# A change to a kernel

A Trainium2 kernel in Tile. Each change is traced through the code before it is run; then its result is given, and at the end why.

## The inputs

From the reference program:

~~~python
D_MODEL = 1024
BATCH = 1
SEQ = 1024
DEPTH = 1
SSM_WIDTH = D_MODEL // 2
SSM_GROUP = 16
SSM_GROUPS = SSM_WIDTH // SSM_GROUP
SSM_STATE = 64
N_HEADS = 8
HEAD_DIM = 64
ATTN_WIDTH = N_HEADS * HEAD_DIM
KV_DIM = HEAD_DIM
IDX_HEADS = 4
IDX_DIM = 64
INDEX_TOPK = 256
Q_BLOCK = 128
N_BRANCH = 2
D_FF = -(-8 * D_MODEL // (3 * 256)) * 256
RMS_EPS = 1e-6
DT_MIN = 1e-3
DT_MAX = 1e-1
IN_SIZES = (SSM_WIDTH, ATTN_WIDTH, KV_DIM, KV_DIM, IDX_HEADS * IDX_DIM, IDX_DIM, IDX_HEADS, N_BRANCH * D_MODEL)
IN_COLS = sum(IN_SIZES)
IN_SPLITS = tuple(int(s) for s in np.cumsum(IN_SIZES)[:-1])
DEPTH_2 = 2
SSD_HEAD_DIM = 64
SSD_WIDTH = D_MODEL
SSD_HEADS = SSD_WIDTH // SSD_HEAD_DIM
SSD_GROUPS = 4
SSD_STATE = 128
SSD_CONV = 4
SSD_CHUNK = 128
SSD_CONV_CH = SSD_WIDTH + 2 * SSD_GROUPS * SSD_STATE
DA_QK_DIM = 64
DA_V_DIM = 128
DA_HEADS = D_MODEL // DA_V_DIM
DA_QK_WIDTH = DA_HEADS * 2 * DA_QK_DIM
DA_WIDTH = DA_HEADS * DA_V_DIM
REL_BUCKETS = 32
REL_MAX_DIST = 128
def setup_inputs(seed=0):
    out = dict(first_inputs(seed))
    for name, value in second_inputs(seed + 1).items():
        if name != "x":
            out[name + "_2"] = value
    return out
def setup_inputs(seed=0):
    import zlib
    import numpy as np
    out = dict(_drawn_inputs(seed))
    spreads = {}
    factors = {'norm1_g': 3.127,
     'A_re': 8.0,
     'B_re': 3.105,
     'B_im': 3.172,
     'C_re': 3.15,
     'C_im': 3.205,
     'b_glu': 8.0,
     'q_norm_g': 8.0,
     'k_norm_g': 8.0,
     'idx_k_norm_g': 6.019}
    for name, (base, spread) in spreads.items():
        noise = np.random.default_rng([zlib.crc32(name.encode()), seed]).standard_normal(out[name].shape)
        drawn = base * np.exp(spread * noise) if base else spread * noise
        out[name] = __import__('jax').numpy.asarray(drawn.astype(out[name].dtype))
    for name, factor in factors.items():
        out[name] = (out[name] * factor).astype(out[name].dtype)
    return out
~~~

## The kernel

This version passes the check below. Parts that the changes do not touch are left out, as marked.

~~~python
import math
from contextlib import ExitStack
from itertools import chain
import concourse.bass as bass
import concourse.tile as tile
from concourse import mybir
F32 = mybir.dt.float32
F32R = mybir.dt.float32r
I32 = mybir.dt.int32
I16 = mybir.dt.int16
U16 = mybir.dt.uint16
BF16 = mybir.dt.bfloat16
# ... lines 13 to 15 left out
PSUM = bass.MemoryType.PSUM
DRAM = bass.MemoryType.DRAM
P = 128
T = 1024
D = 1024
NT = T // P
H2 = 512
EPS = 1e-6
NEG = -1.0e30
# ... lines 25 to 31 stand in the diff
FIRST = 0.63
AIM = 249
OUT = -2.0 ** 101
# ... lines 35 to 42 stand in the diff
    def __init__(self, nc, pool):
        self.nc, self.pool = nc, pool
        self.units, self.keys = [], {}
        self.wide, self.wide_pool, self.pair = {}, None, None
        self.raw, self.parts = {}, {}
        self.pos = 0
        self.limit = 1 << 30
    def add(self, key, w, r0, nk, c0, m):
        self.keys[key] = len(self.units)
        self.units.append((key, w, r0, nk, c0, m))
# ... lines 53 to 56 left out
        t = self.pool.tile([P, 8, P], F32, name="wraw", tag="wraw", bufs=2)
# ... lines 58 to 60 left out
    def split(self, i):
# ... lines 62 to 64 left out
        if key in self.wide and self.wide_pool is None:
# ... lines 66 to 68 left out
        if key in self.wide:
# ... lines 70 to 73 left out
            self.nc.scalar.activation(hi, t, AF.Copy)
# ... lines 75 to 77 left out
        hi = self.pool.tile([P, 8, P], F32R, name="whi", tag="whi", bufs=2)
        lo = self.pool.tile([P, 8, P], F32R, name="wlo", tag="wlo", bufs=2)
        self.nc.scalar.activation(hi[:, :nk, :m], t[:, :nk, :m], AF.Copy)
# ... lines 81 to 108 left out
class Seven:
# ... lines 110 to 124 left out
        self.slot = -1
# ... lines 126 to 128 left out
    def load(self):
        while len(self.raws) < len(self.groups):
# ... lines 131 to 134 left out
            if self.second(g) and self.raw_pool is None:
# ... lines 136 to 141 left out
                    t = self.wp.tile([P, 8, P], F32, name="wraw", tag="wraw", bufs=2)
                self.nc.sync.dma_start(t, w[:, c0 + i * P:c0 + (i + 1) * P].rearrange("(k p) m -> p k m", p=P))
                ts += [t[:, 0:4], t[:, 4:8]]
            self.raws.append(ts)
# ... lines 146 to 157 left out
    def split(self, v, p):
        if isinstance(p, tuple) and p[2]:
            self.w.append(self.kept.pop((v, p[:2])))
# ... lines 161 to 170 left out
        if p == 4:
            self.nc.scalar.activation(hi, a[3], AF.Copy, scale=-1.0)
# ... lines 173 to 176 left out
        self.w.append((hi, lo))
# ... lines 178 to 195 left out
        for _ in range(n):
# ... lines 197 to 218 left out
HALF = (slice(0, H2), slice(H2, T))
def drive(spine, *sides):
    live = [[g, r, 0.0] for g, r in sides]
    for _ in spine:
        for s in live:
            if s[0] is None:
                continue
            s[2] += 1.0
            while s[0] is not None and s[2] >= s[1]:
                s[2] -= s[1]
                if next(s[0], StopIteration) is StopIteration:
                    s[0] = None
    for s in live:
        if s[0] is not None:
            for _ in s[0]:
                pass
def part(g, n):
    for _ in range(n):
        if next(g, StopIteration) is StopIteration:
            return
        yield
# ... lines 240 to 246 stand in the diff
class Body:
    def __init__(self, tc, ctx, ins, out, general=False):
        self.tc, self.nc, self.ctx, self.I = tc, tc.nc, ctx, ins
        self.out, self.general = out[0], general
        self.cp = ctx.enter_context(tc.tile_pool(name="const", bufs=1))
        self.wp = ctx.enter_context(tc.tile_pool(name="w", bufs=1))
        self.pd = ctx.enter_context(tc.tile_pool(name="pd", bufs=3, space=PSUM))
        self.px = ctx.enter_context(tc.tile_pool(name="px", bufs=2, space=PSUM))
        self.po = ctx.enter_context(tc.tile_pool(name="po", bufs=1, space=PSUM))
        self.dram = ctx.enter_context(tc.tile_pool(name="dram", bufs=1, space=DRAM))
        self.ws = Weights(self.nc, self.wp)
        self.later = []
    def psd(self):
        return self.pd.tile([P, H2], F32, name="psd", tag="d")
    def psx(self):
        return self.px.tile([P, T], F32, name="psx", tag="x")
    def pso(self):
        return self.po.tile([P, 4, P], F32, name="po", tag="o")
    def mm(self, *a, **k):
        self.nc.tensor.matmul(*a, **k)
    def tr(self, out, in_, part=0):
        n = in_.shape[0]
        self.nc.tensor.transpose(out, in_, self.ident[part:part + n, part:part + n])
    def rsqrt(self, pool, out, ss, n, tag, eps=None):
# ... lines 271 to 274 left out
        if eps is None:
# ... lines 276 to 280 left out
        for _ in range(3):
# ... lines 282 to 286 left out
    def consts(self):
        nc, cp, I = self.nc, self.cp, self.I
        self.load_x(0)
        self.tables("natural_log_exp_and_others")
        self.ident = cp.tile([P, P], F32, name="ident")
        nc.gpsimd.memset(self.ident, 0.0)
        nc.gpsimd.affine_select(self.ident, self.ident, pattern=[[-1, P]], compare_op=ALU.not_equal,
# ... lines 294 to 307 left out
        tiles = [rows, rows2, rows3]
        self.col = {}
        def put(tile_, r, name, src, n):
# ... lines 311 to 315 left out
        put(rows3, 0, "norm1", v(I["norm1_g"][0]), 8)
        self.cols = [cp.tile([P, t.shape[0]], F32, name=f"cols{i}") for i, t in enumerate(tiles)]
        ps = self.psx()
        self.tr(ps[:, :8], rows3)
# ... lines 320 to 323 left out
        r = put(rows, 0, "norm2", v(I["norm2_g"][0]), 8)
        r = put(rows, r, "nw0", v(I["norm_w_2"][0]), 8)
        r = put(rows, r, "nw1", v(I["norm_w_2"][1]), 8)
        r = put(rows, r, "final", v(I["final_norm_w_2"]), 8)
        r = put(rows, r, "ssdn", v(I["ssd_norm_w_2"][0]), 8)
        r = put(rows, r, "conv_b", v(I["conv_b_2"][0]), 16)
        r = put(rows, r, "D", v(I["D_skip"][0]), 4)
        r = put(rows, r, "b_glu", v(I["b_glu"][0]), 4)
        r = put(rows, r, "hgn", v(I["hgrn_norm_w_2"][0]), 1)
        r = put(rows, r, "subln", v(I["subln_w_2"][0]), 1)
        for name, src in (("qn", "q_norm_g"), ("kn", "k_norm_g"), ("kin", "idx_k_norm_g")):
# ... lines 335 to 338 left out
        r = put(rows, r, "lb0", v(I["hgrn_lower_bounds_2"][0]), 16)
        nrow = put(rows, r, "lb1", v(I["hgrn_lower_bounds_2"][1]), 16)
        r = 0
        for k in range(4):
            r = put(rows2, r, f"cw{k}", v(I["conv_w_2"][0, k]), 16)
        r = put(rows2, r, "A_re", I["A_re"][0].rearrange("(a b) n -> a (b n)", b=2), 16)
        nrow2 = put(rows2, r, "A_im", I["A_im"][0].rearrange("(a b) n -> a (b n)", b=2), 16)
        def turn():
            for _ in range(CONSTS):
                yield
            ps = self.psx()
            self.tr(ps[:, :nrow], rows[:nrow])
            self.tr(ps[:, 512:512 + nrow2], rows2[:nrow2])
            nc.vector.tensor_copy(self.cols[0][:, :nrow], ps[:, :nrow])
            nc.vector.tensor_copy(self.cols[1][:, :nrow2], ps[:, 512:512 + nrow2])
        self.later.append(turn())
# ... lines 355 to 357 left out
    def go_on(self):
        self.later = [g for g in self.later if next(g, StopIteration) is not StopIteration]
    def dense_half(self, key, parts, h, xhi, xlo, evac):
        s = h if isinstance(h, slice) else HALF[h]
        ps = self.psd()[:, :s.stop - s.start]
        for pi, ((whi, wlo, nk, m), k0) in enumerate(parts):
            for k in range(nk):
                hi, lo = xhi[:, k0 + k, s], xlo[:, k0 + k, s]
                last = pi == len(parts) - 1 and k == nk - 1
                self.mm(ps[:m], whi[:, k, :m], hi, start=(pi == 0 and k == 0), stop=False)
                self.mm(ps[:m], whi[:, k, :m], lo, start=False, stop=False)
                self.mm(ps[:m], wlo[:, k, :m], hi, start=False, stop=last)
                if k % 4 == 3:
                    self.go_on()
                    if not last:
# ... lines 373 to 380 left out
    def dense_turned(self, keys, xhi, xlo, evac):
        for key in keys:
            whi, wlo, nk, _ = self.ws.get(key)
        for t in range(0, NT, 2):
            ps = self.psd()
            for i in range(2):
                s = slice((t + i) * P, (t + i + 1) * P)
# ... lines 388 to 404 left out
    def split2(self, hi, lo, src, scale=None):
        nc = self.nc
        if scale is None:
            nc.scalar.activation(hi, src, AF.Copy)
            nc.vector.tensor_sub(lo, src, hi.bitcast(F32))
        else:
            nc.scalar.activation(hi, src, AF.Copy, scale=scale)
            nc.vector.scalar_tensor_tensor(lo, src, scale, hi.bitcast(F32), op0=ALU.mult, op1=ALU.subtract)
    def load_split(self, hi, lo, src, scale=None):
        raw = lo.bitcast(F32)
        self.nc.scalar.dma_start(raw, src)
        self.split2(hi, lo, raw, scale)
class Block1(Body):
    def pool(self, name, side=None, **k):
        kw = {"name": name, "bufs": 1, "reuse_waits": "tile"}
        if side is not None:
            kw["side"] = side
        kw.update(k)
        return self.tc.tile_pool(**kw)
    def load_x(self, h):
        for i in range(4 * h, 4 * h + 4):
            t = self.xin.tile([P, D], F32, name="xt", tag="xt", bufs=NT)
            self.nc.sync.dma_start(t, self.I["x"][0][i * P:(i + 1) * P, :])
            self.xt.append(t)
    def norm_in(self, h, hhi, hlo):
        nc, xp = self.nc, self.xin
        xt = self.xt[4 * h:4 * h + 4]
        for i0 in range(0, 4, 2):
            ss = xp.tile([P, 2], F32, name="ss", tag="ss", bufs=4)
            rs = xp.tile([P, 2], F32, name="rs", tag="rs", bufs=4)
            for i in range(2):
                sq = xp.tile([P, D], BF16, name="sq", tag="sq", bufs=1)
                nc.scalar.activation(sq, xt[i0 + i], AF.Square, accum_out=ss[:, i:i + 1])
            self.rsqrt(xp, rs, ss, D, f"n{i0}")
            for i in range(2):
                x, r = xt[i0 + i], rs[:, i:i + 1]
                if SCALE[h][i0 + i] == "A":
                    nc.scalar.activation(x, x, AF.Copy, scale=r)
                else:
                    (nc.gpsimd if SCALE[h][i0 + i] == "P" else nc.vector).tensor_scalar(x, x, r, None, op0=ALU.mult)
        yield
        for k in range(0, 8, 2):
            ps = self.psx()
            for e in range(2):
                for i in range(4):
                    self.tr(ps[:, e * H2 + i * P:e * H2 + (i + 1) * P], xt[i][:, (k + e) * P:(k + e + 1) * P])
                self.split2(hhi[:, k + e, HALF[h]], hlo[:, k + e, HALF[h]], ps[:, HALF[e]], self.c("norm1", k + e))
            yield
    def k_norm(self, pool, kf, g, put, wait, v=None, vt=None, a=0):
        nc = self.nc
        r = slice(a, a + 64)
        sq = pool.tile([P, H2], F32, name="hsq", tag="hsq", bufs=1)[r]
# ... lines 457 to 462 stand in the diff
            nc.vector.tensor_copy(vt, px[:, :256])
        yield
        px = self.pso().rearrange("p a b -> p (a b)")
        for i in range(4):
            self.mm(px[:, i:i + 1], sq[:, i * P:(i + 1) * P], self.ones[r, 0:1], start=True, stop=True)
        rs = pool.tile([P, 4], F32, name="krs", tag="krs", bufs=2)
        self.rsqrt(pool, rs, px[:, 0:4], 64, "kr")
        for _ in range(wait):
            yield
        px = self.pso().rearrange("p a b -> p (a b)")
        for i in range(4):
            self.mm(px[r, i * P:(i + 1) * P], rs[:, i:i + 1].to_broadcast([P, 64]), self.ident, start=True, stop=True)
        nc.vector.scalar_tensor_tensor(kf, kf, g[r], px[r], op0=ALU.mult, op1=ALU.mult)
        put(kf)
    def stack(self, dst, src, a):
        nc = self.nc
        nc.scalar.activation(dst[a:a + 64], src, AF.Copy)
        nc.vector.tensor_sub(dst[64 - a:128 - a], src, dst[a:a + 64].bitcast(F32))
    def stack_swapped(self, dst, src, a, first):
        nc = self.nc
        nc.scalar.activation(dst[64 - a:128 - a], src, AF.Copy)
# ... lines 484 to 495 left out
    def s5_params(self, cp):
        nc, I = self.nc, self.I
        with self.pool("s5p", "left") as tp:
# ... lines 499 to 548 left out
            nc.vector.reciprocal(den, den)
# ... lines 550 to 561 left out
        nc.vector.tensor_reduce(self.mask16, self.ident.rearrange("p (a b) -> p b a", b=16), axis=AX.X, op=ALU.add)
    def s5_setup(self, pool, half):
        nc, I = self.nc, self.I
        G, g0 = 8, half * 8
        gs = slice(g0, g0 + G)
# ... lines 567 to 580 left out
        ps = self.psx()
        for o in range(2):
            for q in range(2):
                self.tr(ps[:, (o * 2 + q) * P:(o * 2 + q + 1) * P], craw[:, o, q])
        pv = ps[:, :512].rearrange("n (o a b p) -> n o a b p", o=2, a=G, b=2)
        for b in range(2):
            r = slice(b * 64, b * 64 + 64)
# ... lines 588 to 591 left out
        cfb = [self.cf[:, o, gs][:, :, None].to_broadcast([P, G, 16]) for o in range(2)]
# ... lines 593 to 595 left out
        for b in range(2):
            r = slice(b * 64, b * 64 + 64)
# ... lines 598 to 600 left out
        def pwb(o):
            return self.pw[:, o, gs][:, :, :, None].to_broadcast(sh)
        def ccb(o):
            return cc[:, o][:, :, None, :].to_broadcast(sh)
# ... lines 605 to 610 left out
        for _ in range(S5W[0]):
            yield
        psk = self.psx()
# ... lines 614 to 630 left out
        def prb(o):
            return self.pwr[:, o, gs][:, :, :, None].to_broadcast(sh)
        def btb(o):
            return bt[:, o][:, :, None, :].to_broadcast(sh)
# ... lines 635 to 640 left out
        for _ in range(S5W[1]):
            yield
        self.bpt = bpt = pool.tile([P, 2, G, P], F32, name="bpt", tag="C")
        for ri in range(2):
            ps = self.psx()
            for g in range(G):
                self.tr(ps[:, g * P:(g + 1) * P], bp[:, ri, g].rearrange("n j p -> n (j p)"))
            nc.scalar.activation(bpt[:, ri].rearrange("q g n -> q (g n)"), ps, AF.Copy)
            yield
    def s5_run(self, pool, half, ud, ys):
        nc = self.nc
        G, gs = 8, slice(half * 8, half * 8 + 8)
        U = pool.tile([P, 16, P], F32, name="U", tag="B0")
        for f in range(2):
            ut = pool.tile([P, T], F32, name="uT", tag="A")
            nc.sync.dma_start(ut, ud[half * 2 + f])
            ps = self.psx()
            for j in range(8):
                self.tr(ps[:, j * P:(j + 1) * P], ut[:, j::8])
            tm = pool.tile([P, 8, 8, 16], F32, name="tm", tag="ut")
            nc.scalar.activation(tm.rearrange("c g j p -> c j g p"),
                                 ps.rearrange("c (j g p) -> c j g p", j=8, g=8), AF.Copy)
            yield
            ps = self.psx()
            for g in range(8):
                self.tr(ps[:, g * P:(g + 1) * P], tm[:, g].rearrange("c j p -> c (j p)"))
            nc.scalar.activation(U[:, f * 8:(f + 1) * 8].rearrange("q g c -> q (g c)"), ps, AF.Copy)
# ... lines 668 to 670 left out
        for q in range(2):
            ps = self.psx()
            for g in range(4 * q, 4 * q + 4):
                for ri in range(2):
                    for b in range(2):
                        r = slice(b * 64, b * 64 + 64)
                        c0 = (ri * 4 + g % 4) * P
                        self.mm(ps[r, c0:c0 + P], self.bpt[:, ri, g, r], U[:, 2 * g + b], start=True, stop=True)
            nc.scalar.activation(S[:, :, 4 * q:4 * q + 4, 1:129],
                                 ps.rearrange("n (r g c) -> n r g c", r=2, g=4), AF.Copy)
# ... lines 681 to 688 left out
        def axpy(outr, outi, inr, ini, k, shape):
            wr = self.bw[:, 0, gs, k][:, :, None].to_broadcast(shape)
            wi = self.bw[:, 1, gs, k][:, :, None].to_broadcast(shape)
# ... lines 692 to 695 left out
            v.tensor_mul(t[0], inr, wr)
            g.tensor_tensor(t[2], inr, wi, op=ALU.mult)
            v.tensor_mul(t[1], ini, wi)
            g.tensor_tensor(t[3], ini, wr, op=ALU.mult)
            v.tensor_add(outr, outr, t[0])
            g.tensor_tensor(outi, outi, t[2], op=ALU.add)
            v.tensor_sub(outr, outr, t[1])
# ... lines 703 to 719 stand in the diff
            ps = self.psx()
            yb = pool.tile([P, 8, P], F32, name="yb", tag="ut")
            for b in range(2):
                r = slice(b * 64, b * 64 + 64)
                for gl in range(4):
                    g = f * 4 + gl
                    o = ps[:, b * H2 + gl * P:b * H2 + (gl + 1) * P]
# ... lines 727 to 734 left out
            ps = self.psx()
            for j in range(8):
                self.tr(ps[:, j * P:(j + 1) * P], yb[:, j])
            ys(half * 2 + f, ps.rearrange("f (j c) -> f j c", j=8))
            yield
    def idx_scores(self, pool, isc, off, qis, kis, wit, sums=None):
        nc = self.nc
        for i in range(2, NT):
            S = (i + 1) * P
            dst = isc[:, off[i]:off[i] + S]
            for hd in range(4):
                ps = self.psx()
# ... lines 747 to 756 left out
                elif hd == 3 and sums is not None:
                    nc.vector.scalar_tensor_tensor(dst, rl[:, :S], w, dst, op0=ALU.mult, op1=ALU.add,
                                                   accum_out=sums[:, 0, i - 2:i - 1])
                    sq = pool.tile([P, T], BF16, name="isq", tag="isq", bufs=1)
                    nc.scalar.activation(sq[:, :S], dst, AF.Square, accum_out=sums[:, 1, i - 2:i - 1])
# ... lines 762 to 767 left out
    def select_near(self, pool, isc, off, mb, moff, sums, tab):
        nc, v = self.nc, self.nc.vector
        nq = NT - 2
# ... lines 771 to 787 left out
        v.tensor_mul(step, pw, dev[:, None, :].to_broadcast([P, ROUNDS, nq]))
# ... lines 789 to 819 left out
        v.tensor_tensor(w8, w8, cnt[:, :, None].to_broadcast([P, nq, 8]), op=ALU.is_equal)
# ... lines 821 to 827 left out
        for q in range(nq):
# ... lines 829 to 835 left out
            last = 0.0
            for n0, c0 in enumerate(range(0, S, H2)):
# ... lines 838 to 840 left out
                v.tensor_tensor_scan(rk[:, :n], e, e, last, op0=ALU.add, op1=ALU.max)
                v.scalar_tensor_tensor(e, rk[:, :n], d[:, q:q + 1], e, op0=ALU.is_le, op1=ALU.mult,
                                       accum_out=ties[:, n0, q:q + 1])
                last = rk[:, n - 1:n]
            v.tensor_tensor(gt, gt, eq, op=ALU.add)
            nc.scalar.activation(dst, gt, AF.Identity, scale=-NEG, bias=neg[:, 0:1])
# ... lines 847 to 851 left out
    def select(self, pool, isc, off, mb, moff):
        nc, v = self.nc, self.nc.vector
        nq, nd = NT - 2, SEL_DVE
# ... lines 855 to 868 left out
        for q in range(nq):
            s = slice(off[q + 2], off[q + 2] + (q + 3) * P)
            keys.append(hk[:, s])
            half.append(isc[:, s].bitcast(U16).rearrange("p (n h) -> p n h", h=2))
# ... lines 873 to 905 left out
        for q in range(nq):
            lo, up = temp(q, "rk"), temp(q, "eq")
            nc.scalar.activation(lo, half[q][:, :, 0], AF.Identity, scale=sg[:, 0, q:q + 1], bias=sg[:, 1, q:q + 1])
# ... lines 909 to 919 left out
        for q in range(nq):
# ... lines 921 to 928 left out
            last = 0.0
            for c0 in range(0, S, H2):
# ... lines 931 to 933 left out
                v.tensor_tensor_scan(rk[:, :n], e, e, last, op0=ALU.add, op1=ALU.max)
                v.scalar_tensor_tensor(e, rk[:, :n], cnt[:, q:q + 1], e, op0=ALU.is_le, op1=ALU.mult)
                last = rk[:, n - 1:n]
            v.tensor_tensor(gt, gt, eq, op=ALU.add)
            nc.scalar.activation(dst, gt, AF.Identity, scale=-NEG, bias=neg[:, 0:1])
            yield
    def attend(self, pool, qd, kst, vt, qrs, mb, moff, yatd):
        nc = self.nc
        def scores(hp, i):
            S = (i + 1) * P
            p = pool.tile([P, 2, T], F32, name="p", tag="p", bufs=2)
            sm = pool.tile([P, 8], F32, name="sm", tag="sm", bufs=4)
            for e in range(2):
                ps = self.psx()
                for v in range(2):
                    for c0 in range(0, S, H2):
                        n = max(256, min(H2, S - c0))
                        self.mm(ps[:, c0:c0 + n], qst[:, e, i * P:(i + 1) * P], kst[:, v, c0:c0 + n],
                                start=(v == 0), stop=(v == 1), skip_group_check=True)
# ... lines 953 to 965 stand in the diff
                n = min(4, i + 1 - t0)
                ps = self.psx()
                for t in range(n):
                    for e in range(2):
                        self.tr(ps[:, (t * 2 + e) * P:(t * 2 + e + 1) * P], p[:, e, (t0 + t) * P:(t0 + t + 1) * P])
                pt = pool.tile([P, 4, 2, P], F32, name="pt", tag="pt", bufs=2)
                dst = pt[:, :n].rearrange("s t e q -> s (t e q)")
                if t0 == 0:
                    nc.scalar.activation(dst, ps[:, :n * 256], AF.Copy)
                else:
# ... lines 976 to 996 stand in the diff
            nc.sync.dma_start(qf, qd[hp])
# ... lines 998 to 1004 stand in the diff
                yield
# ... lines 1006 to 1019 stand in the diff
        w_in = I["w_in"][0]
        order = [("ki", 1408, 68), ("qi0", 1152, 128), ("qi1", 1280, 128)]
        order += [(f"u{m}", m * P, P) for m in range(4)]
        order += [("kv", 1024, 128)]
        order += [(f"q{m}", 512 + m * P, P) for m in range(4)]
        gates = [(f"gs{m}", 1476 + m * P, P) for m in range(8)] + [(f"ga{m}", 2500 + m * P, P) for m in range(8)]
        for key, c0, m in order + gates[:GATES]:
# ... lines 1027 to 1052 left out
        self.prjq = self.esq.enter_context(self.pool("prjq", "left"))
        self.xin = self.esn.enter_context(self.pool("xin", "left"))
        self.xt = []
    def block1(self):
        nc, I, ws = self.nc, self.I, self.ws
# ... lines 1058 to 1060 left out
        for _ in part(norm, 3):
# ... lines 1062 to 1066 left out
        yatd = self.dram.tile([4, P, T], F32, name="yatd")
        outer, pp, esq, qp = self.outer, self.prj, self.esq, self.prjq
        kst = outer.tile([P, 2, T], F32R, name="kst")
        vt = outer.tile([P, NT, 64], F32, name="vt")
        qrs = outer.tile([P, 2, NT, 8], F32, name="qrs")
        wit = outer.tile([P, NT, 4], F32, name="wit")
        moff = [P * i * (i + 1) // 2 for i in range(NT + 1)]
        mb = outer.tile([P, moff[NT]], BF16, name="mb")
# ... lines 1075 to 1079 left out
        off = [0, 0] + [moff[i] - moff[2] for i in range(2, NT)]
# ... lines 1081 to 1084 left out
        qss = qp.tile([P, NT, 8], F32, name="qss")
        def ev_idx(key, h, ps):
            s = slice(h * H2, h * H2 + H2)
            if key == "ki":
                kf = qp.tile([P, H2], F32, name="kif", tag="qn", bufs=2)
                nc.scalar.activation(kf[0:68], ps[0:68], AF.Copy)
                def put(kn):
                    self.stack(kis[:, 0, s], kn, 0)
                    self.stack_swapped(kis[:, 1, s], kn, 0, kis[:, 0, s])
                def rest():
                    pw = self.pso().rearrange("p a b -> p (a b)")
                    for i in range(4):
                        self.tr(pw[:, i * 4:(i + 1) * 4], kf[64:68, i * P:(i + 1) * P], 64)
                    nc.vector.tensor_scalar(wit[:, 4 * h:4 * h + 4].rearrange("p a b -> p (a b)"), pw[:, :16], 0.0625,
                                            None, op0=ALU.mult)
                    yield from self.k_norm(qp, kf[0:64], self.c("kin"), put, WAIT[0])
                self.later.append(rest())
# ... lines 1102 to 1105 left out
        drive(self.dense_pair(["ki", "qi0"], hhi, hlo, ev_idx), (norm, TUNE[0]))
        self.esn.close()
        gqk = qp.tile([P, 1], F32, name="gqk")
        nc.vector.tensor_mul(gqk, self.c("qn"), self.c("kn"))
        kk = qp.tile([P, H2], F32, name="kk")
        self.s5_params(self.s5c)
        esi = ExitStack()
        isc = esi.enter_context(self.pool("isc", "left")).tile([P, moff[NT] - moff[2]], F32, name="isc")
        for _ in self.dense(["qi1"], hhi, hlo, ev_idx):
            pass
        sums = tab = None
        if not self.general:
            sums = qp.tile([P, 2, NT - 2], F32, name="sums")
            tab = qp.tile([P, I["search"].shape[1]], F32, name="tab")
            nc.sync.dma_start(tab, I["search"])
        scores = self.idx_scores(xp, isc, off, qis, kis, wit, sums)
        def ev_prj(key, h, ps):
            s = slice(h * H2, h * H2 + H2)
            if key[0] == "u":
                u = pp.tile([P, H2], F32, name="u", tag="ga", bufs=2)
                nc.scalar.activation(u, ps, AF.Copy)
                nc.sync.dma_start(ud[int(key[1:])][:, s], u)
            elif key == "kv":
# ... lines 1129 to 1135 stand in the diff
                    self.stack_swapped(kst[:, 1 - h, s], kn, a, kst[:, h, s])
                self.later.append(self.k_norm(qp, kf, gqk, put, WAIT[1], vf[64:128],
                                              vt[:, 4 * h:4 * h + 4].rearrange("p a b -> p (a b)"), a))
            elif key[0] == "q":
                m = int(key[1:])
                qn = qp.tile([P, H2], F32, name="qn", tag="qn", bufs=2)
                nc.scalar.activation(qn, ps, AF.Copy)
                nc.sync.dma_start(qd[m][:, s], qn)
                sq = qp.tile([P, H2], F32, name="hsq", tag="hsq", bufs=1)
                nc.scalar.activation(sq, ps, AF.Square)
                def rest():
                    yield
                    yield
                    px = self.pso().rearrange("p a b -> p (a b)")
                    for i in range(4):
                        self.mm(px[:, 2 * i:2 * i + 2], sq[:, i * P:(i + 1) * P], self.blk[:, 0:P:64], start=True, stop=True)
                    nc.vector.tensor_copy(qss[:, 4 * h:4 * h + 4, 2 * m:2 * m + 2], px[:, :8].rearrange("p (i e) -> p i e", i=4))
                    if key == "q3" and h == 1:
                        self.rsqrt(qp, qrs[:, 0].rearrange("p i e -> p (i e)"), qss.rearrange("p i e -> p (i e)"), 64, "qr")
                        nc.vector.tensor_scalar(qrs[:, 1], qrs[:, 0], -0.125, None, op0=ALU.mult)
                        nc.vector.tensor_scalar(qrs[:, 0], qrs[:, 0], 0.125, None, op0=ALU.mult)
                self.later.append(rest())
        for _ in scores:
# ... lines 1159 to 1162 left out
        if self.general:
# ... lines 1164 to 1172 left out
        def ev_rest(key, h, ps):
            if key[0] != "g":
                return ev_prj(key, h, ps)
            s = slice(h * H2, h * H2 + H2)
# ... lines 1177 to 1179 left out
            nc.scalar.activation(g, ps, AF.Tanh, scale=0.5)
# ... lines 1181 to 1191 left out
        drive(self.dense([f"u{m}" for m in range(4)] + rest, hhi, hlo, ev_rest), (sel, TUNE[1]), (part(s5, S5N), TUNE[2]))
        while self.later:
# ... lines 1194 to 1199 left out
        att = self.attend(ap, qd, kst, vt, qrs, mb, moff, yatd)
# ... lines 1201 to 1212 left out
        for _ in part(spine, TUNE[11]):
            pass
        drive(spine, (weave(att, s5_end(), TUNE[8]), TUNE[3]))
# ... lines 1216 to 1223 left out
        def ev_glu(key, h, ps):
            m = int(key[3:])
            s = slice(h * H2, h * H2 + H2)
            sg = pp.tile([P, H2], F32, name="sg", tag="ga", bufs=2)
            nc.scalar.activation(sg, ps, AF.Tanh, scale=0.5, bias=hbg[:, m:m + 1])
# ... lines 1229 to 1232 left out
        for _ in self.dense([f"glu{m}" for m in range(4)], yhi, ylo, ev_glu):
# ... lines 1234 to 1238 left out
        def fill():
            for f in range(4):
                for s in HALF:
                    self.load_split(yahi[:, f, s], yalo[:, f, s], yatd[f][:, s])
# ... lines 1243 to 1245 left out
        def ev_mrg(key, h, ps):
            m = int(key[2:])
            s = slice(h * H2, h * H2 + H2)
# ... lines 1249 to 1276 left out
        with self.pool("xld", "right") as xl:
            def ev_wo(key, h, ps):
                m = int(key[2:])
                s = HALF[h]
                xc = xl.tile([P, 4, P], F32, name="xc", tag="xc", bufs=3)
                nc.scalar.dma_start(xc, I["x"][0][h * H2:(h + 1) * H2, m * P:(m + 1) * P].rearrange("(i p) d -> p i d", p=P))
                def rest():
                    yield
                    pt = self.psx()
                    for i in range(4):
                        self.tr(pt[:, i * P:(i + 1) * P], xc[:, i])
                    t = xh[m] = rp.tile([P, H2], F32, name=f"xh{m}", tag=f"xh{m}")
                    nc.scalar.activation(t, pt[:, :H2], AF.Copy)
# ... lines 1290 to 1292 left out
                self.later.append(rest())
            for h in range(2):
                for _ in self.dense([f"wo{m}" for m in range(8)], mhi, mlo, ev_wo, (h,), ("", "'")[h]):
                    pass
                if h == 0:
                    self.later.append(self.norm_first(rp, xh, "norm2", x))
                else:
                    sev.feed(8)
            while self.later:
# ... lines 1302 to 1306 left out
        def new(name, bufs=1):
            return fp.tile([P, H2], F32, name=name, tag=name, bufs=bufs)
        wait = []
        def store(g, i, j):
            wait.append((hd[g // 2 * 2 + i][:, HALF[j]], sil.pop((g // 2, i, j))))
        def stores():
            while wait:
                nc.sync.dma_start(*wait.pop(0))
        def ev_up(g, p, bank):
            b = st.setdefault(g, {})
            v, gate, pair = nc.vector, g % 2 == 0, g // 2
            if isinstance(p, tuple):
                r, k, j = p
                if k == 0 and bank is None:
                    b[r, j] = self.psd()
                elif k == 1 and bank is not None:
# ... lines 1323 to 1331 left out
            if bank is None:
# ... lines 1333 to 1346 left out
            if p == 1:
                b["p1"] = new("p1", 2)
                nc.scalar.activation(b["p1"], bank, AF.Copy)
# ... lines 1350 to 1360 left out
            elif p == 5:
                stores()
                b["p5"] = new("p5")
                nc.scalar.activation(b["p5"], bank, AF.Copy)
# ... lines 1365 to 1394 left out
        with self.pool("ffd", "right") as fp:
# ... lines 1396 to 1399 left out
            def fill(n, a):
                p0, p1 = parts[n]
                for s in HALF:
# ... lines 1403 to 1407 left out
            def ev_dn(key, h, ps):
                p0, m = (int(x) for x in key[2:].split("_"))
                s = HALF[h]
# ... lines 1411 to 1440 left out
    def norm_scale(self, pool, h):
        ps = self.pso().rearrange("p a b -> p (a b)")
# ... lines 1443 to 1447 left out
        pb = self.psx()
# ... lines 1449 to 1504 left out
    def square_acc(self, pool, acc, x, m, s):
# ... lines 1506 to 1508 left out
        else:
            sq = pool.tile([P, H2], F32, name="sq", tag="sq", bufs=1)[:, :s.stop - s.start]
# ... lines 1511 to 1527 left out
class Block2(Block1):
    def even_setup(self):
        nc, I, cp, ws = self.nc, self.I, self.cp, self.ws
# ... lines 1531 to 1550 left out
    def ssd(self, uhi, ulo):
        nc, I = self.nc, self.I
# ... lines 1553 to 1573 left out
        live = {}
# ... lines 1575 to 1649 left out
            at = tp.tile([P, P], F32, name="at")
            v.tensor_copy(at, ps[:, 0:P])
            nc.sync.dma_start(acd, at)
        def group(g):
# ... lines 1654 to 1709 left out
            def values(c, sc, ce, st):
                cs = slice(c * P, c * P + P)
                po = self.pso()
                for t in range(2):
                    for e in range(2):
                        h = 2 * t + e
                        o = po[e * 64:e * 64 + 64, t]
                        self.mm(o, X[:, c, h], sc[:, h], start=True, stop=(c == 0))
                        if c:
                            self.mm(o, st[:, h], ce[:, h], start=False, stop=True)
                y = sp.tile([P, 2, P], F32, name="y", tag="y", bufs=2)
                for t in range(2):
                    v.scalar_tensor_tensor(y[:, t], xs[t][:, cs], dcol[:, 2 * g + t:2 * g + t + 1], po[:, t],
                                           op0=ALU.mult, op1=ALU.add)
                    nc.gpsimd.tensor_tensor(y[:, t], y[:, t], sz[t][:, cs], op=ALU.mult)
                q2 = sp.tile([P, 2, P], F32, name="q2", tag="q2", bufs=2)
                nc.scalar.activation(q2, y, AF.Square)
                if g == 0:
                    v.tensor_add(acc[:, cs], q2[:, 0], q2[:, 1])
                else:
                    v.tensor_add(acc[:, cs], acc[:, cs], q2[:, 0])
                    v.tensor_add(acc[:, cs], acc[:, cs], q2[:, 1])
                nc.sync.dma_start(yad[2 * g:2 * g + 2, :, cs].rearrange("t p l -> p t l"), y)
            st = last = None
            for c in range(8):
# ... lines 1735 to 1739 left out
                last, st = (c, sc, ce, st), sn
# ... lines 1741 to 1755 left out
        def end():
            yield from side
            es.close()
            px = self.pso().rearrange("p a b -> p (a b)")
# ... lines 1760 to 1770 left out
    def bias_rows(self, tp):
        nc, v, rb = self.nc, self.nc.vector, self.I["rel_bias_2"]
# ... lines 1773 to 1797 left out
        nc, I = self.nc, self.I
# ... lines 1799 to 1814 left out
    def diff_head(self, pool, h, live, ybd):
        nc = self.nc
        v = nc.vector
        qs, ks, vt, sg = live.pop(f"q{h}"), live.pop(f"k{h}"), live.pop(f"v{h}"), live.pop(f"g{h}")
# ... lines 1819 to 1821 left out
        sm = pool.tile([P, 6, 8], F32, name="dsm", tag="dsm", bufs=2)
# ... lines 1823 to 1835 left out
        def softmax(i, p):
            S = (i + 1) * P
            v.tensor_scalar(sm[:, 0:2, i:i + 1], sm[:, 0:2, i:i + 1], -0.125, None, op0=ALU.mult)
            for c in range(2):
                nc.scalar.activation(p[:, c, :S], p[:, c, :S], AF.Exp, bias=sm[:, c, i:i + 1], scale=0.125,
                                     accum_out=sm[:, 2 + c, i:i + 1])
            r = sm[:, 4, i:i + 1]
            v.reciprocal(r, sm[:, 3, i:i + 1])
            v.scalar_tensor_tensor(r, r, self.lam, sm[:, 2, i:i + 1], op0=ALU.mult, op1=ALU.mult)
            v.scalar_tensor_tensor(p[:, 0, :S], p[:, 1, :S], r, p[:, 0, :S], op0=ALU.mult, op1=ALU.add)
        def turn(i, p):
            S = (i + 1) * P
            ps = self.psx()
            for t in range(i + 1):
                self.tr(ps[:, t * P:(t + 1) * P], p[:, 0, t * P:(t + 1) * P])
            pt = pool.tile([P, 8, P], F32, name="pt", tag="pt", bufs=2)
            n0 = (i + 2) // 2 * P
            ptf = pt.rearrange("p t q -> p (t q)")
            nc.scalar.activation(ptf[:, :n0], ps[:, :n0], AF.Copy)
            if S > n0:
                v.tensor_copy(ptf[:, n0:S], ps[:, n0:S])
            return pt
        def values(i, pt):
            po = self.pso()
            for t in range(i + 1):
                self.mm(po[:, 0], pt[:, t], vt[:, t], start=(t == 0), stop=(t == i))
            sq = pool.tile([P, P], F32, name="osq", tag="osq", bufs=2)
            nc.scalar.activation(sq, po[:, 0], AF.Square, accum_out=sm[:, 5, i:i + 1])
            v.tensor_copy(oo[:, i], po[:, 0])
        ps, pts = {}, {}
# ... lines 1866 to 1889 left out
        ps = self.psx()
# ... lines 1891 to 1893 left out
        v.scalar_tensor_tensor(yb, ps, self.subw, sg, op0=ALU.mult, op1=ALU.mult)
        nc.sync.dma_start(ybd[h], yb)
        yield
    def even(self):
# ... lines 1898 to 1921 left out
        live = {}
        def ev(key, h, ps):
# ... lines 1924 to 1938 left out
            elif n == "v":
                if h == 0:
                    live[nm] = pool.tile([P, 8, P], F32, name="vt", tag="vt")
                vf = pool.tile([P, H2], F32, name="vf", tag="vf", bufs=1)
                nc.scalar.activation(vf, ps, AF.Copy)
                vt = live[nm]
                def rest():
                    px = self.psx()
# ... lines 1947 to 1994 left out
        def last():
# ... lines 1996 to 2016 left out
        for _ in self.dense([f"eo1_{m}" for m in range(8)], b1[0], b1[1], ev_o1):
# ... lines 2018 to 2032 left out
class Block3(Block2):
# ... lines 2034 to 2063 left out
    def hgrn_head(self, pool, h, live, yod):
        nc, v = self.nc, self.nc.vector
        kt, qt, vt, sg, gam = (live.pop(f"{n}{h}") for n in ("kt", "qt", "vt", "sg", "gam"))
        am = self.am[h % 2]
        ps = self.psx()
# ... lines 2069 to 2073 left out
        ps = self.psx()
# ... lines 2075 to 2083 left out
        ps = self.psx()
# ... lines 2085 to 2098 left out
        for q in range(2):
            po = self.pso()
# ... lines 2101 to 2106 left out
            sq = pool.tile([P, 4, P], F32, name="osq", tag="osq")
# ... lines 2108 to 2115 left out
        ps = self.psx()
# ... lines 2117 to 2122 left out
    def odd(self):
# ... lines 2124 to 2131 left out
        hp = es.enter_context(self.pool("hgrn", "right"))
# ... lines 2133 to 2145 left out
        live = {}
# ... lines 2147 to 2202 left out
        def spine(h):
            if h % 2 == 0:
                vt = hp.tile([P, 8, 2, P], F32, name="vt", tag="vt", bufs=2)
# ... lines 2206 to 2212 left out
                def ev_vf(key, hf, ps):
                    vf = hv.tile([P, H2], F32, name="vf", tag="vf", bufs=2)
                    nc.scalar.activation(vf, ps, AF.Copy)
                    px = self.psx()
# ... lines 2217 to 2238 left out
        def last():
# ... lines 2240 to 2253 left out
        ps = self.psx()
# ... lines 2255 to 2267 left out
    def exact_heads(self):
# ... lines 2269 to 2273 left out
        with self.pool("exact", "right") as xp:
# ... lines 2275 to 2280 left out
            vt = xp.tile([P, P], F32, name="vt")
            e = xp.tile([P, P], F32, name="e")
            x = xp.tile([P, P], F32, name="x")
            with tc.For_i(0, 16, 1) as h:
# ... lines 2285 to 2288 left out
                with tc.For_i(0, 8, 1) as c:
                    nc.sync.dma_start(un, self.xod[:, :, bass.ds(c * P, P)].rearrange("k p t -> p k t"))
                    px = self.psx()
                    for kk in range(8):
                        sq = xp.tile([P, P], F32, name="sqx", tag="sqx", bufs=2)
# ... lines 2294 to 2299 left out
                    for n in (1, 0, 2, 3):
# ... lines 2301 to 2303 left out
                        if n == 2:
                            v.tensor_copy(vv, ps)
                            px = self.psx()
# ... lines 2307 to 2322 left out
                    po = self.pso()
# ... lines 2324 to 2332 left out
                    px = self.psx()
# ... lines 2334 to 2380 left out
        for _ in load(a[0], a[1], range(8), 2):
# ... lines 2382 to 2386 left out
        for _ in load(a[0], a[1], range(12, 16)):
# ... lines 2388 to 2412 left out
    def final_rows(self, pool, tiles):
        nc, n = self.nc, len(tiles)
        rs = None
        for j, i in enumerate(tiles):
# ... lines 2417 to 2419 left out
            if rs is None:
                px = self.pso().rearrange("p a b -> p (a b)")
# ... lines 2422 to 2470 left out
def kernel(**inputs):
# ... lines 2472 to 2477 left out
    for name in _INS + list(tables):
        a = tables[name]() if name in tables else _np.ascontiguousarray(inputs[name])
        arrays[f"in_{name}_dram"] = a
        args.append(nc.dram_tensor(f"in_{name}_dram", a.shape, mybir.dt.from_np(a.dtype), kind="ExternalInput").ap())
    args.append(nc.dram_tensor("out_0_dram", (1, T, D), F32, kind="ExternalOutput").ap())
# ... lines 2483 to 2486 left out
~~~

## The check

Each version is built for the chip and then run in the instruction-level simulator with its race detector on. The run must end, and the outputs must be finite and agree with the reference within bounds. A version can fail by a data race, a semaphore race, a deadlock, NaN or inf, wrong values, a read of memory that it has not written, or a refusal by the build. The simulator fills memory that was never written with NaN and refuses most reads of bytes that still belong to an earlier tile. Tile gives a tile its slot at its first write; tiles of one tag take their slots in the order in which the code first writes them, while other ready work may be reordered; a deadlock over slots is found when the kernel is built. The race detector takes semaphore waits and drains, with what follows from them, as order. Queue order serves between TensorE's matmuls and transposes, except in the row-tile case below; on another engine it does not order a compute instruction's write after an earlier compute instruction's read, whatever the distance. It also counts as data races, when nothing orders them, two engines on one PSUM bank and 32-partition quadrant, reads included; two matmuls from different row tiles of one tiling mode into one bank and quadrant; and two Pool instructions in which different Q7 cores both read or both write the same 16 partitions, the cores being counted from each operand's start partition. A wait on an engine's compute instruction covers its earlier compute instructions. Most reads of SBUF or PSUM bytes last written under another tensor's name are refused, padding included.

## Change 1, to the kernel above

~~~diff
--- before.py
+++ after.py
@@ -25,7 +25,7 @@
 TOPK = 256
 PI = math.pi
 LIM = 76.0
-TUNE = [0.4, 0.4, 3, 0, 0.65, 0.55, 1, 1.0, 2, 0.5, 0.5, 4]
+TUNE = [0.4, 0.4, 3, 0, 0.65, 0.55, 1, 1.0, 1.4, 0.5, 0.5, 4]
 SEL_DVE = 4
 SEL_ACT = (0, 4, 5)
 ROUNDS = 14
@@ -35,8 +35,7 @@
 GATES = 6
 SCALE = ("AVAV", "VVAV")
 CONSTS = 4
-WAIT = [2, 12]
-YAT = 1
+WAIT = [2, 8]
 S5N = 19
 S5W = [6, 4, 1]
 class Weights:
@@ -240,7 +239,7 @@
 def weave(main, side, n):
     for i, _ in enumerate(main):
         yield
-        if i % n == n - 1:
+        if int((i + 1) / n) > int(i / n):
             next(side, None)
             yield
     yield from side
@@ -457,6 +456,8 @@
         nc.gpsimd.tensor_tensor(sq, kf, kf, op=ALU.mult)
         yield
         if vt is not None:
+            for _ in range(0 if self.general else 4):
+                yield
             px = self.pso().rearrange("p a b -> p (a b)")
             for i in range(4):
                 self.tr(px[:, i * 64:(i + 1) * 64], v[:, i * P:(i + 1) * P], 64)
@@ -703,17 +704,15 @@
             g.tensor_tensor(outi, outi, t[3], op=ALU.add)
         for i in range(1, 8):
             axpy(Sb[:, 0, :, :, i], Sb[:, 1, :, :, i], Sb[:, 0, :, :, i - 1], Sb[:, 1, :, :, i - 1], 0, [P, G, 16])
-            if i % 2:
-                yield
+            yield
         E = Sb[:, :, :, :, 7]
         for lev, k in ((1, 7), (2, 8), (4, 9), (8, 10)):
             n = 16 - lev
             axpy(E[:, 0, :, lev:], E[:, 1, :, lev:], E[:, 0, :, :n], E[:, 1, :, :n], k, [P, G, n])
-        yield
+            yield
         for i in range(7):
             axpy(Sb[:, 0, :, 1:, i], Sb[:, 1, :, 1:, i], E[:, 0, :, :15], E[:, 1, :, :15], i, [P, G, 15])
-            if i % 2:
-                yield
+            yield
         for _ in range(S5W[2]):
             yield
         for f in range(2):
@@ -953,13 +952,13 @@
                 nc.vector.tensor_tensor_reduce(p[:, e, :S], ps[:, :S], mb[:, moff[i]:moff[i] + S], 1.0, -3.0e38,
                                                op0=ALU.add, op1=ALU.max, accum_out=sm[:, e:e + 1])
             return p, sm
-        def softmax(hp, i, p, sm):
+        def softmax(hp, i, p, sm, rec):
             S = (i + 1) * P
             nc.vector.tensor_mul(sm[:, 2:4], sm[:, 0:2], qrs[:, 1, i, 2 * hp:2 * hp + 2])
             for e in range(2):
                 nc.scalar.activation(p[:, e, :S], p[:, e, :S], AF.Exp, bias=sm[:, 2 + e:3 + e],
                                      scale=qrs[:, 0, i, 2 * hp + e:2 * hp + e + 1], accum_out=sm[:, 4 + e:5 + e])
-            nc.vector.reciprocal(sm[:, 6:8], sm[:, 4:6])
+            nc.vector.reciprocal(rec[:, i], sm[:, 4:6])
         def turn(i, p):
             pts = []
             for t0 in range(0, i + 1, 4):
@@ -976,21 +975,22 @@
                     nc.vector.tensor_copy(dst, ps[:, :n * 256])
                 pts.append((t0, n, pt))
             return pts
-        def values(hp, i, pts, sm, yat):
+        def values(hp, i, pts, rec, yat):
             po = self.pso()
-            rb = pool.tile([P, P], F32, name="rb", tag="rb", bufs=2)
-            for e in range(2):
-                self.mm(po[e * 64:e * 64 + 64, 1], sm[:, 6 + e:7 + e].to_broadcast([P, 64]), self.ident,
-                        start=True, stop=True)
-            nc.scalar.activation(rb, po[:, 1], AF.Copy)
             for t0, n, pt in pts:
                 for t in range(n):
                     for e in range(2):
                         self.mm(po[e * 64:e * 64 + 64, 0], vt[:, t0 + t], pt[:, t, e],
                                 start=(t0 + t == 0), stop=(t0 + t == i), skip_group_check=True)
-            nc.vector.tensor_mul(yat[:, i * P:(i + 1) * P], po[:, 0], rb)
-            if i == NT - 1:
-                nc.sync.dma_start(yatd[hp], yat)
+            nc.scalar.activation(yat[i // 4][:, i % 4 * P:(i % 4 + 1) * P], po[:, 0], AF.Copy)
+        def scale(hp, i, pts, rec, yat):
+            ps, h = self.psx(), i // 4
+            for j in range(4):
+                for e in range(2):
+                    self.mm(ps[e * 64:e * 64 + 64, j * P:(j + 1) * P], rec[:, 4 * h + j, e:e + 1].to_broadcast([P, 64]),
+                            self.ident, start=True, stop=True)
+            nc.vector.tensor_mul(yat[h], yat[h], ps[:, :H2])
+            nc.sync.dma_start(yatd[hp][:, HALF[h]], yat[h])
         turned = last = None
         for hp in range(4):
             qf = pool.tile([P, T], F32, name="qf", tag="qf", bufs=1)
@@ -998,7 +998,8 @@
             qst = pool.tile([P, 2, T], F32R, name="qst", tag="qst", bufs=1)
             for e in range(2):
                 self.stack(qst[:, e], qf[e * 64:e * 64 + 64], e * 64)
-            yat = pool.tile([P, T], F32, name="yat", tag="yat", bufs=YAT)
+            yat = [pool.tile([P, H2], F32, name="yat", tag="yat", bufs=2) for _ in range(2)]
+            rec = pool.tile([P, NT, 2], F32, name="rec", tag="rec", bufs=2)
             yield
             for i in range(NT):
                 p, sm = scores(hp, i)
@@ -1006,14 +1007,19 @@
                 if turned is not None:
                     values(*turned)
                     yield
+                    if turned[1] % 4 == 3:
+                        scale(*turned)
+                        yield
                 if last is not None:
                     turned = *last[:2], turn(last[1], last[2]), *last[3:]
                     yield
-                softmax(hp, i, p, sm)
-                last = hp, i, p, sm, yat
+                softmax(hp, i, p, sm, rec)
+                last = hp, i, p, rec, yat
         values(*turned)
         yield
-        values(*last[:2], turn(last[1], last[2]), *last[3:])
+        turned = *last[:2], turn(last[1], last[2]), *last[3:]
+        values(*turned)
+        scale(*turned)
         yield
     def block1_units(self):
         I, ws = self.I, self.ws
@@ -1129,7 +1135,7 @@
                 a = 64 * h
                 kf = kk[a:a + 64]
                 nc.scalar.activation(kf, ps[0:64], AF.Copy)
-                vf = qp.tile([P, H2], F32, name="kvf", tag="qn", bufs=2)
+                vf = qp.tile([P, H2], F32, name="kvf", tag="qn" if self.general else "kvf", bufs=2)
                 nc.scalar.activation(vf[64:128], ps[64:128], AF.Copy)
                 def put(kn):
                     self.stack(kst[:, h, s], kn, a)
~~~

### Trace

1. The hunks, in diff order.
- `TUNE[8]` goes from 2 to 1.4. It is the `n` of `weave(att, s5_end(), TUNE[8])`.
- `WAIT[1]` goes from 12 to 8, and `YAT` is removed.
- `weave` tests `int((i + 1) / n) > int(i / n)`.
- `k_norm` yields four more times before the `v` transposes when not general. This touches PSUM tag `o` (one buffer) and the lifetime of `sq` (tag `hsq`, one buffer).
- `s5_run` yields more often.
- `softmax` writes `rec[:, i]` in place of `sm[:, 6:8]`.
- `values` drops `rb` and its matmuls and evacuates by ScalarE. A new `scale` takes a `psx`, multiplies, and stores half a row.
- `yat` becomes two `[P, H2]` tiles with two buffers, and `rec` is `[P, 8, 2]` with two buffers.
- The loop and tail of `attend` call `scale`.
- `vf` gets its own tag `kvf` when not general.

2. `weave` with n = 1.4: i=0 gives int(0.71)=0, no side step. i=1 gives int(1.43)=1 against 0, a side step. i=2 gives int(2.14)=2 against 1, a side step. With an integer n the test equals the old one. `yield from side` still drains the remainder, so no side work is lost. Closed.

3. `s5_run` yields: the E levels run in the same code order, and yields only let other traced work fall between them. The printed accesses keep their per-tile dependencies. Closed for values; the pool tags in the left-out lines cannot be checked.

4. Tuple shapes in `attend`. `last = hp, i, p, rec, yat`; `turned = *last[:2], turn(...), *last[3:]` is `(hp, i, pts, rec, yat)`. `values` and `scale` each take five arguments in that order. First trips: at i=0 both are None. At i=1, `turned` becomes tile 0. At i=2, `values` handles tile 0. At i=5, tile 3 is finished and `scale` runs with h=0, reading `rec[:, 0..3]`, written by the softmaxes of i=0..3. Tile 7 of a head is finished at i=1 of the next head. In the tail, `values` does (3,6), then (3,7) with `scale` h=1. All eight half rows of `yatd` are stored. Closed.

5. Slots of `yat` and `rec`. `yat[0]` of head 1 is first written at its i=2, while head 0's `yat[1]` was scaled at i=1, and head 0's `yat[0]` was stored earlier. `rec` of head 1 is first written at i=0 while head 0's is still wanted, and two buffers cover that. Head 2 comes long after. Closed by the `bufs=2` lines.

6. `scale` arithmetic: each matmul is rec broadcast to 64 columns against the identity, giving rec[n] on 64 partitions, columns `j * P`. Four times 128 is 512 fp32 values, one bank. Every matmul is single-shot with `start=True`. The Trainium skill's PSUM page says this clears bits, not data, so earlier columns survive. K is 128 in all of them, so no row tiles differ. `tensor_mul(yat[h], yat[h], ps[:, :H2])` has one PSUM input. Multiplying after the sum is the same scaling. Closed.

7. Space: `yat` stays at 4 KiB, `rb` frees 1 KiB, and `rec` is small. `kvf` adds 2 × 2 KiB in `prjq`. The total of that side cannot be formed because pools are left out. Open, small.

8. `k_norm`, by steps of its generator with `vt` given. Step 1 writes `sq` and yields. In the old version, step 2 transposes `v` and step 3 runs `self.mm(px[:, i:i + 1], sq[...])`. Now steps 2 to 5 are empty yields, step 6 transposes, and step 7 is the matmul on `sq`. The second `px` lies wait steps later: 3+12=15 before, 7+8=15 now. The end is unchanged, but `sq` is held four steps longer.

9. Does anything else want tag `hsq` in that time? Yes: `sq = qp.tile([P, H2], F32, name="hsq", tag="hsq", bufs=1)` in the `q` branch uses the same pool `qp`. Its `rest` yields twice, so its matmul on `sq` is at step 3.

10. Trip counts. `dense_half` calls `go_on` at k=3 and k=7, two per half with eight k tiles. The weight list puts `("kv", ...)` directly before `q0`. The lines that build `rest` are left out; the printed weight order is what can be followed. Count calls from the evacuation of `kv` half 0, with halves inside keys:
- Calls 1 and 2: first generator (K0) steps 1, 2. Then K1 is appended.
- Call 3: K1 step 1 gives `sq` of K1 its code position, second in `hsq`.
- After call 4: `q0` half 0 is evacuated. Its `hsq` tile is third, and its `rest` is appended.
- Call 7: K0 step 7 uses its `sq`; then `rest` step 3 takes a `pso` and multiplies the third `hsq` tile.
- Call 8: K1 step 6, transposes, with another `pso`.
- Call 9: K1 step 7, the matmul that reads K1's `sq`, with another `pso`.

11. Can this order be met? The third `hsq` tile needs the only slot, which K1's `sq` keeps until its matmul of call 9. That matmul writes an `o` tile coming after the `o` tile of `rest` (call 7), and tag `o` has one buffer first written in code order. The `rest` tile is first written by a matmul that reads the third `hsq` tile. So: `Square` of q0 waits for K1's matmul, K1's matmul waits for the `o` tile of `rest`, and that waits for `Square` of q0. This is a cycle, independent of timing.

12. Was it absent before? The old K1 matmul is at its step 3, call 5, before `rest` at call 7. Both users consumed `sq` at step 3, so `hsq` and `o` were taken in the same order. With halves outside keys, K0 would meet q0 the same way: matmul at call 7, `rest` of q0 at 2+3=5. The order inverts too. Only four or more calls between `kv` and `q0`, for instance a gate unit placed there, would avoid it.

13. Does the new `kvf` tag help? It frees tag `qn`, so `vf` does not block q's `qn` tiles. It does nothing for `hsq`, still one buffer. The general path takes zero extra yields and keeps the old order.

14. Ranking: the `attend` rewrite holds together on the printed lines. The four yields invert the order of two single-buffer tags, `hsq` and `o`, on every schedule if `q0` follows `kv` as in the weight list. The remaining doubts are the left-out composition of `rest` and the 4 KiB of `kvf`. The forecast is a deadlock over slots, found at the build.

Verdict before the run: it deadlocks (chance of passing: 36 in 100).

### Result

The version deadlocked.

~~~text
DeadlockException: Deadlock detected!
Tile whi_2038 (needed by I-2040, InstActivation from kernel.py::79) is waiting for a slot of tag 'whi' (without tag= or offset=, a tile's tag is its name) of pool 'w' (bufs=2); all of that tag's slots are held by whi_1816, whi_1890.
Tile hsq_1852 (needed by I-1853, InstActivation from kernel.py::1151) is waiting for a slot of tag 'hsq' (without tag= or offset=, a tile's tag is its name) of pool 'prjq' (bufs=1); all of that tag's slots are held by hsq_1835.
Tile wraw_2042 (needed by I-2043, InstDMACopy from kernel.py::58) is waiting for a slot of tag 'wraw' (without tag= or offset=, a tile's tag is its name) of pool 'w' (bufs=2); all of that tag's slots are held by wraw_1820, wraw_1894.
Tile psd_1958 (needed by I-1959, InstMatmult from kernel.py::265) is waiting for a slot of tag 'd' of pool 'pd' (bufs=3); all of that tag's slots are held by psd_1822, psd_1854, psd_1896.
Tile mt_2872 (needed by I-2873, InstDMACopy from kernel.py::686) is waiting for a slot of tag 'C' of pool 's5_0' (bufs=1); all of that tag's slots are held by bpt_2350.
If the tiles on a line above must be live at the same time, raise bufs= for their tag or give some of them another tag.
  line 2489, in kernel: with tile.TileContext(nc) as tc:
~~~

## Trying a fix

Step 11 found this fault. `hsq_1852`, wanted by the `Square` at line 1151, waits for `hsq_1835`, most likely the second `k_norm` square; tag `o` closes the circle. The repair puts that matmul back at step 3 and still delays the `v` transposes.

~~~diff
--- before.py
+++ after.py
@@ -456,4 +456,10 @@
         nc.gpsimd.tensor_tensor(sq, kf, kf, op=ALU.mult)
         yield
+        yield
+        px = self.pso().rearrange("p a b -> p (a b)")
+        for i in range(4):
+            self.mm(px[:, i:i + 1], sq[:, i * P:(i + 1) * P], self.ones[r, 0:1], start=True, stop=True)
+        rs = pool.tile([P, 4], F32, name="krs", tag="krs", bufs=2)
+        self.rsqrt(pool, rs, px[:, 0:4], 64, "kr")
         if vt is not None:
             for _ in range(0 if self.general else 4):
@@ -463,10 +469,4 @@
                 self.tr(px[:, i * 64:(i + 1) * 64], v[:, i * P:(i + 1) * P], 64)
             nc.vector.tensor_copy(vt, px[:, :256])
-        yield
-        px = self.pso().rearrange("p a b -> p (a b)")
-        for i in range(4):
-            self.mm(px[:, i:i + 1], sq[:, i * P:(i + 1) * P], self.ones[r, 0:1], start=True, stop=True)
-        rs = pool.tile([P, 4], F32, name="krs", tag="krs", bufs=2)
-        self.rsqrt(pool, rs, px[:, 0:4], 64, "kr")
         for _ in range(wait):
             yield
~~~

The matmul on `sq` returns to step 3, so `hsq` and `o` are taken in one order again. The moved transposes, at step 7, read only `vf`, which has its own tag and two buffers, so their `o` tile needs no `hsq` slot. The last `px` still comes at step 15, and `krs` has two buffers for the two halves. The 4 KiB of `kvf`, and a fault behind the deadlock in the left-out pools, remain the risks; a pass is likelier. Chance of passing: 77 in 100.

The patched version passed the check.

The run confirms that the build now orders the instructions and that the check passes; the patched version was not run on a chip. The patch cures the fault and gives up only the four-step delay of the `sq` matmul and `rsqrt`. "read only `vf`" is false: the transposes also read `self.ident`. A separate tag for the `kv` square would be another place to mend, untried, for 2 KiB more.

## Why change 1 failed

By the stated rule, tiles of one tag are first written in code order. Where two generators share two single-buffer tags, and each frees its tile of the first by an instruction that writes a tile of the second, they must therefore take both in one order. Before the change each user of `hsq` read it at its third step, so the one that asked for `hsq` first also reached its `o` tile first. The message prints the `hsq` wait; the `o` link comes from the code.

On a chip. The build stops while the instructions are being ordered, so no program exists and nothing reaches a chip.

The trace in hindsight. Steps 10 and 11 decided it: the call count inverts `hsq` against `o`. Step 12 is false in "Only four or more calls between `kv` and `q0`": two suffice. With two extra calls, `rest` makes its matmul at the seventh call of the `kv` half 1 generator, the call in which that generator reads `sq`. It stands earlier in `later`, so its `o` tile comes first.

Step 10 leaned on left-out lines for the unit order. The id spacing supports it: between psd_1854 and psd_1896 there is room for 24 matmuls, six ids of the `kv` half 0 generator's step 6, five ids of the next evacuation, and the weight split from whi_1890.

The space doubt of step 7 is settled, since the patched version keeps `kvf`.

To carry over. When yields are added to a generator that holds a tile of a tag whose slots can all be taken, recount at which call its last read falls against other generators that share that tag and a second such tag. If the last read needs a slot of the second tag, check that both tags are taken in the same order.
